# A change to a kernel

A Trainium2 kernel in raw Bass. Each change is traced through the code before it is run; then its result is given, and at the end why.

## The inputs

From the reference program:

~~~python
D_MODEL = 1024
BATCH = 1
SEQ = 128
DEPTH = 2
DEC_BATCH = 1
DEC_SEQ = 512
PAST_LEN = 128
GRID_W = 64
N_EVEN = (DEPTH + 1) // 2
N_ODD = DEPTH // 2
RET_WIDTH = 3 * D_MODEL // 4
RET_DV = 128
RET_HEADS = RET_WIDTH // RET_DV
RET_DK = 128
RET_CHUNK = 128
ROPE_BASE = 10000.0
FNET_WIDTH = D_MODEL // 4
FNET_GROUPS = 4
FNET_GDIM = FNET_WIDTH // FNET_GROUPS
AB_IN = 2 * RET_HEADS * RET_DK + 2 * RET_WIDTH + FNET_WIDTH
AB_MIX = RET_WIDTH + FNET_WIDTH
CONV_K = 31
PEER_HEADS = 8
PEER_NKEYS = 128
PEER_EXPERTS = PEER_NKEYS * PEER_NKEYS
PEER_TOPK = 16
PEER_DQ = 256
PEER_DQH = PEER_DQ // 2
PEER_BLOCK = 128
EPS = 1e-6
GN_EPS = 1e-5
kernel_name = "hybrid_retention_fnet_conformer_peer_diffusion_step"
F32 = jnp.float32
_drawn_inputs = setup_inputs
def setup_inputs(seed: int = 0) -> dict:
    key = jax.random.key(seed)
    ks = jax.random.split(key, 32)
    def nrm(k, shape, scale):
        return jax.random.normal(k, shape, F32) * scale
    D = D_MODEL
    decay_base = jnp.asarray(np.log(2.0 ** (5.0 + np.arange(RET_HEADS)) - 1.0), F32)
    return {
        "x_prompt": nrm(ks[0], (BATCH, SEQ, D), 1.0),
        "x_sample": nrm(ks[1], (DEC_BATCH, DEC_SEQ, D), 1.0),
        "state_ret_fwd": nrm(ks[2], (DEC_BATCH, N_EVEN, RET_HEADS, RET_DK, RET_DV), 1.0),
        "state_ret_bwd": nrm(ks[3], (DEC_BATCH, N_EVEN, RET_HEADS, RET_DK, RET_DV), 1.0),
        "c": nrm(ks[4], (DEC_BATCH, D), 1.0),
        "c_ctx": nrm(ks[5], (D,), 1.0),
        "norm_gain": 1.0 + nrm(ks[6], (DEPTH, 2, D), 0.02),
        "final_gain": 1.0 + nrm(ks[7], (D,), 0.02),
        "ada_w": nrm(ks[8], (DEPTH, D, 6 * D), 0.5 * D ** -0.5),
        "ada_b": nrm(ks[9], (DEPTH, 6 * D), 0.02),
        "ab_w_in": nrm(ks[10], (N_EVEN, D, AB_IN), D ** -0.5),
        "ab_w_out": nrm(ks[11], (N_EVEN, AB_MIX, D), AB_MIX ** -0.5),
        "ret_decay_fwd": decay_base[None, :] + nrm(ks[12], (N_EVEN, RET_HEADS), 0.05),
        "ret_decay_bwd": decay_base[None, :] + nrm(ks[13], (N_EVEN, RET_HEADS), 0.05),
        "conv_w_in": nrm(ks[14], (N_ODD, D, 2 * D), D ** -0.5),
        "conv_dw_w": nrm(ks[15], (N_ODD, CONV_K, D), CONV_K ** -0.5),
        "conv_dw_b": nrm(ks[16], (N_ODD, D), 0.02),
        "conv_ln_g": 1.0 + nrm(ks[17], (N_ODD, D), 0.02),
        "conv_ln_b": nrm(ks[18], (N_ODD, D), 0.02),
        "conv_w_out": nrm(ks[19], (N_ODD, D, D), D ** -0.5),
        "peer_w_q": nrm(ks[20], (DEPTH, D, PEER_HEADS * PEER_DQ), D ** -0.5),
        "peer_sub_keys": nrm(ks[21], (DEPTH, PEER_HEADS, 2, PEER_NKEYS, PEER_DQH), PEER_DQH ** -0.5),
        "peer_u": nrm(ks[22], (DEPTH, PEER_EXPERTS, D), D ** -0.5),
        "peer_v": nrm(ks[23], (DEPTH, PEER_EXPERTS, D), PEER_HEADS ** -0.5),
    }
def setup_inputs(seed=0):
    import zlib
    import numpy as np
    out = dict(_drawn_inputs(seed))
    spreads = {}
    factors = {'final_gain': 2.87, 'conv_dw_b': 6.812, 'conv_ln_g': 8.0, 'conv_ln_b': 8.0}
    for name, (base, spread) in spreads.items():
        noise = np.random.default_rng([zlib.crc32(name.encode()), seed]).standard_normal(out[name].shape)
        drawn = base * np.exp(spread * noise) if base else spread * noise
        out[name] = __import__('jax').numpy.asarray(drawn.astype(out[name].dtype))
    for name, factor in factors.items():
        out[name] = (out[name] * factor).astype(out[name].dtype)
    return out
~~~

## The kernel

This version passes the check below. Parts that the changes do not touch are left out, as marked.

~~~python
from contextlib import ExitStack
import numpy as np
import concourse.bass as bass
from concourse import mybir
F32 = mybir.dt.float32
U32 = mybir.dt.uint32
ALU = mybir.AluOpType
ACT = mybir.ActivationFunctionType
AX = mybir.AxisListType
P = 128
D = 1024
KT = D // P
BLOCKS = 5
LATENT = BLOCKS - 1
T = BLOCKS * P
# ... lines 16 to 18 left out
RW = HEADS * DK
HALF = RW // 2
TAPS = 31
PAD = TAPS // 2
UW = (P + 2 * PAD) + (LATENT * P + 2 * PAD)
YW = UW - 2 * PAD
LAT_Y = P + 2 * PAD
PHEADS = 8
TOPK = 16
NKEYS = 128
EXPERTS = NKEYS * NKEYS
AHEAD = 2
# ... lines 31 to 33 left out
PE_TILES = 2
NQ = BLOCKS * PHEADS
# ... lines 36 to 38 left out
LAYERS = 2
C_IDENT, C_IOTA, C_POS = 0, 128, 144
C_REL, C_MASK = 148, 404
C_ROPE = 660
# ... lines 43 to 46 left out
def constants():
# ... lines 48 to 60 left out
    for half, pos in enumerate((tok // GRID_W, tok % GRID_W)):
        ang = pos.astype(np.float32)[:, :, None] * freqs
        for which, fn in enumerate((np.cos, np.sin)):
            for b in range(LATENT):
                at = C_ROPE + which * LATENT * 64 + b * 64 + half * nf
# ... lines 66 to 80 left out
class Count:
    def __init__(self, sem):
        self.sem, self.base, self.n = sem, 0, 0
    def mark(self, ins):
        ins.then_inc(self.sem, 1)
        self.n += 1
        return self.n
    def now(self):
        return self.base + self.n
# ... lines 90 to 94 left out
def program(nc, x_in, cond_t, norm_gain, final_gain, ada_w, ada_b, ada_fix_in, ab_w_in, ab_w_out, decays, states,
            conv_w_in, conv_cols, conv_w_out, peer_w_q, keys_t, peer_u, peer_v, const, dft,
            y_out, new_states, mod_rows):
    ctx = ExitStack()
    with ctx:
# ... lines 100 to 105 left out
        x = sb("x", [P, BLOCKS, D])
        work = sb("work", [P, 5120 + (NQ + AHEAD) * 256])
        hT_t = sb("hT", [P, KT * T])
        bc = sb("bc", [P, 6, D])
# ... lines 110 to 117 left out
        dots = sb("dots", [P, 2, TOPK])
        bank = ctx.enter_context(nc.psum_tensor("bank", [P, 8, 512], F32))
        ident = keep[:, C_IDENT:C_IDENT + P]
        iota = keep[:, C_IOTA:C_IOTA + TOPK]
# ... lines 122 to 128 stand in the diff
        v_tok = work[:, 5 * RW:10 * RW].rearrange("p (b n) -> p b n", b=BLOCKS)
        gates = work[:, 10 * RW:15 * RW].rearrange("p (b n) -> p b n", b=BLOCKS)
        qT = work[:, 15 * RW:20 * RW].rearrange("p (h t) -> p h t", h=HEADS)
        dft_p = work[:, 20 * RW:20 * RW + 512]
# ... lines 133 to 135 left out
        bcf = bc[:, :, :].rearrange("p a d -> p (a d)")
        s_b = bcf[:, 0:4 * RW].rearrange("p (c n) -> p c n", c=LATENT)
# ... lines 138 to 140 left out
        rope = diagf[:, RW:RW + 2 * LATENT * 64].rearrange("p (w b c f) -> p w b c f", w=2, b=LATENT, c=2)
# ... lines 142 to 161 left out
        warm = sb("warm", [P, 5])
        u_pad = work[:, 0:KT * UW].rearrange("p (k t) -> p k t", k=KT)
        y_conv = work[:, KT * UW:KT * (UW + YW)].rearrange("p (k t) -> p k t", k=KT)
        w0 = KT * (UW + YW)
        sig = [work[:, w0 + i * T:w0 + (i + 1) * T] for i in range(2)]
# ... lines 167 to 204 left out
        ada_sums = sem("ada_sums")
        ada_taken = sem("ada_taken")
        rows_ready = sem("rows_ready")
        rows_out = sem("rows_out")
        ab_in = per_stage("ab_in", 5)
        gate_in = per_stage("gate_in", 4)
# ... lines 211 to 216 left out
        x_done = per_stage("x_done", 4)
# ... lines 218 to 233 left out
        ret_turned = sem("ret_turned"); retT_ready = sem("retT_ready")
        states_in = sem("states_in"); states_out = sem("states_out"); x_back = sem("x_back")
        conv_in = sem("conv_in"); glu_sums = sem("glu_sums"); sig_ready = sem("sig_ready")
        u_ready = sem("u_ready"); conv_ready = sem("conv_ready")
# ... lines 238 to 243 left out
        out_sums = per_stage("out_sums", LAYERS)
        out_taken = per_stage("out_taken", LAYERS)
# ... lines 246 to 257 left out
        block_out = per_stage("block_out", LAYERS)
        passed_v = sem("passed_v"); passed_a = sem("passed_a"); passed_p = sem("passed_p")
        y_ready = sem("y_ready"); y_stored = sem("y_stored")
        def tall(w, c0, n):
            return w[:, c0:c0 + n].rearrange("(k p) n -> p k n", p=P)
        def slot(s, n):
            return ring[:, s * 4096:s * 4096 + KT * n].rearrange("p (k n) -> p k n", k=KT)
        chunks = []
        def chunk(parts, s, done, after=None):
            chunks.append((parts, s, done, after))
            return len(chunks) - 1
        CH = 512
        ADA = 6 * D // CH
        ada_c = [chunk([(slot(c % 4, CH), tall(ada_w[0], c * CH, CH))], c % 4, (ada_sums, c + 1)) for c in range(ADA)]
        ab_c = [chunk([(slot(c % 2, HALF), tall(ab_w_in, c * HALF, HALF))], c % 2, (proj, 5 * c + 5))
# ... lines 273 to 284 stand in the diff
            landed_at.append((slot_in[s], so_far[s]))
        def arrived(eng, c):
            eng.wait_ge(*landed_at[c])
# ... lines 288 to 299 left out
        segs = [(0, P, 0, PAD, 0), (P, LATENT * P, LAT_Y, P + 3 * PAD, 1)]
# ... lines 301 to 321 left out
        def part(i, n):
            return slice(i * n, (i + 1) * n) if isinstance(i, int) else bass.ds(i * n, n)
        block = ctx.enter_context(nc.Block())
# ... lines 325 to 331 stand in the diff
                    for par in range(2):
                        h = h2 * 2 + par
                        sp.wait_ge(wq_sums[l], h * 2 - 2)
                        sp.dma_start(wide_w[par], peer_w_q[l][:, bass.ds(h * QC, QC)].rearrange("(k p) n -> p k n", p=P))\
# ... lines 336 to 338 left out
                sp.wait_ge(wq_sums[0], 2 * PHEADS)
                for j in range(2):
                    sp.dma_start(wide_w[j], tall(ada_w[1], j * QC, QC)).then_inc(w_in[j], 16)
                with sp.Fori(1, ADA2 // 2) as j2:
                    for par in range(2):
                        j = j2 * 2 + par
                        sp.wait_ge(ada2_sums, j - 1)
                        sp.dma_start(wide_w[par], ada_w[1][:, bass.ds(j * QC, QC)].rearrange("(k p) n -> p k n", p=P))\
                            .then_inc(w_in[par], 16)
                        sp.wait_ge(ada2_raw, j)
                        sp.dma_start(mod_rows[1][:, bass.ds(j * QC - 2 * QC, QC)], ada_raw[par]).then_inc(ada2_out[par], 16)
                for par in range(2):
                    j = ADA2 - 2 + par
                    sp.wait_ge(ada2_raw, j + 2)
                    sp.dma_start(mod_rows[1][:, j * QC:(j + 1) * QC], ada_raw[par]).then_inc(ada2_out[par], 16)
                for par in range(2):
                    sp.wait_ge(ada2_out[par], 16 * (ADA2 // 2 + 1))
                sp.dma_start(ada_fix[:, 0, :], mod_rows[1].rearrange("c (r n) -> (c r) n", n=P)).then_inc(ada2_in, 16)
                sp.dma_start(ada_fix[:, 1:4, :], ada_fix_in.rearrange("a p n -> p a n")).then_inc(ada2_in, 16)
            last_in_slot = {}
            for c, (parts, s, done, after) in enumerate(chunks):
                if c == before_cin:
                    peer_weights(0)
                if s in last_in_slot:
                    sp.wait_ge(*chunks[last_in_slot[s]][2])
                if after:
                    sp.wait_ge(*after)
                last_in_slot[s] = c
                for dst, src in parts:
                    sp.dma_start(dst, src).then_inc(slot_in[s], 16)
            peer_weights(1)
            for b in range(BLOCKS):
                sp.wait_ge(y_ready, b + 1)
                sp.dma_start(y_out[b * P:(b + 1) * P, :], peer_out[:, b, :]).then_inc(y_stored, 16)
            sp.wait_ge(y_stored, 16 * BLOCKS)
            sp.wait_ge(states_out, 32)
        @block.gpsimd
        def _(pool):
# ... lines 377 to 379 left out
            load(rows, ada_b[0:1, :].to_broadcast([2, 6 * D]), loaded)
            load(keep[:, :], const[:, 0:C_KEEP], loaded)
            load(gain_rows, norm_gain[:, 0:2 * D].to_broadcast([2, 2 * D]), loaded)
# ... lines 383 to 386 left out
            def norm_rows(s):
                l, sub = s // 2, s % 2
                for kind in range(2):
                    for i, r in enumerate((3 * sub + 1, 3 * sub)):
                        load(bc[:, 2 * i + kind, :], mod_rows[l, kind:kind + 1, r * D:(r + 1) * D].to_broadcast([P, D]), ab_in[s])
            def gate_rows(s):
                l, sub = s // 2, s % 2
# ... lines 394 to 404 stand in the diff
            load(dft_p, const[:, C_DFTF:C_DFTF + 512], even_consts)
            pool.wait_ge(state_ready, 5)
            for i in range(2):
# ... lines 408 to 411 left out
            load(x[:, :, :], x_in.rearrange("(b p) d -> p b d", p=P), x_back)
            norm_rows(1)
            for l in range(LAYERS):
# ... lines 415 to 421 stand in the diff
                    pool.wait_ge(x_done[1], BLOCKS)
                    gate_rows(2)
                    pool.wait_ge(tap_used, PE_TILES * TAPS)
                    norm_rows(3)
                pool.wait_ge(x_done[2 * l], BLOCKS)
                gate_rows(2 * l + 1)
# ... lines 428 to 430 left out
                pool.wait_ge(out_sums[l], 2 * BLOCKS)
# ... lines 432 to 454 left out
            pool.wait_ge(x_done[3], BLOCKS)
            load(bc[:, 0, :], final_gain.to_broadcast([P, D]), ab_in[4])
        @block.tensor
        def _(pe):
            def mm(out, lhsT, rhs, start, stop, **kw):
                return nc.tensor.matmul(out, lhsT, rhs, start=start, stop=stop, **kw)
            pe.wait_ge(cond_ready, 1)
            for c in range(ADA):
                arrived(pe, ada_c[c])
                if c >= 4:
                    pe.wait_ge(ada_taken, c - 3)
                for k in range(KT):
                    last = mm(bank[0:2, c % 4, :], cond[:, k, :], slot(c % 4, CH)[:, k, :], k == 0, k == KT - 1)
                last.then_inc(ada_sums, 1)
            def turn(s):
                for b in range(BLOCKS):
# ... lines 471 to 473 left out
                    b0 = 2 * (b % 4)
                    for k in range(KT):
                        last = nc.tensor.transpose(bank[:, b0 + k // 4, (k % 4) * P:(k % 4 + 1) * P],
# ... lines 477 to 490 stand in the diff
                def queries(h, par):
                    pe.wait_ge(w_in[par], (h + (2 - par)) * 8 + l * (PHEADS + ADA2) * 8)
                    for half in range(2):
# ... lines 494 to 497 left out
                        for k in range(KT):
                            mm(bank[:, b0, :], w[:, k, :], hT[:, k, 0:512], k == 0, k == KT - 1)
                        for k in range(KT):
                            last = mm(bank[:, b0 + 1, 0:P], w[:, k, :], hT[:, k, 512:T], k == 0, k == KT - 1)
                        last.then_inc(wq_sums[l], 1)
                def ada_chunk(j, par):
                    pe.wait_ge(w_in[par], (j + (2 - par)) * 8 + PHEADS * 8)
                    pe.wait_ge(ada2_raw, j + 1)
                    for k in range(KT):
                        last = mm(bank[0:2, 7, 0:QC], cond[:, k, :], wide_w[par][:, k, :], k == 0, k == KT - 1)
                    last.then_inc(ada2_sums, 1)
                def score(h):
                    for s in range(2):
                        last = mm(bank[:, 4, s * P:(s + 1) * P], qcur[:, s, :],
# ... lines 512 to 522 left out
                def open_block(b):
                    pe.wait_ge(block_out[l], b + 1)
# ... lines 525 to 536 left out
                def sums(b, h):
                    n = b * PHEADS + h
                    for k in range(TOPK):
                        pe.wait_ge(diag_ready[l], n * TOPK + k + 1)
                        pe.wait_ge(v_in[k % V_RING], (l * NQ * 2 + n * 2 + k // V_RING + 1) * 16)
                        for half in range(2):
                            last = mm(bank[:, half, :], diag[:, k, :],
# ... lines 544 to 564 left out
                        two_heads(b, h2, (ada, ada))
                    two_heads(b, PHEADS // 2 - 1, (ada, ada))
                for b, what in ((ADA2 // PHEADS, ada), (BLOCKS - 1, None)):
                    two_heads(b, 0, (what, what), opens=True)
# ... lines 569 to 574 stand in the diff
                if b == 0:
                    arrived(pe, ab_c[c])
                if i >= 4:
                    pe.wait_ge(*takes[i - 4])
                for k in range(KT):
                    last = mm(bank[:, i % 4, 0:HALF], hT[:, k, b * P:(b + 1) * P], slot(c % 2, HALF)[:, k, :],
# ... lines 581 to 596 left out
            for c in range(2):
                pe.wait_ge(*takes[36 + 2 * c])
                pe.wait_ge(*takes[37 + 2 * c])
                for t0, n, bk in ((0, 512, 2 * c), (512, P, 2 * c + 1)):
                    for k in range(KT):
                        last = mm(bank[:, bk, 0:n], slot(0, 256)[:, k, c * P:(c + 1) * P], hT[:, k, t0:t0 + n],
# ... lines 603 to 606 left out
            for b in range(BLOCKS):
                pe.wait_ge(fT_ready, 2)
                for c in range(2):
                    last = mm(bank[:, b, c * 256:(c + 1) * 256] if b < 4 else bank[:, 4, c * 256:(c + 1) * 256],
# ... lines 611 to 614 left out
            dft_s = ring[:, 4096:8192].rearrange("p (w b n) -> p w b n", w=2, b=LATENT)
            for c in range(2):
                for w in range(2):
                    for b in range(LATENT):
                        mm(bank[:, c, :], fmix[:, b + 1, c, w, :], dft_s[:, w, b, :], w + b == 0, w == 1 and b == LATENT - 1)
                for w in range(2):
                    last = mm(bank[:, 2 + c, 0:P], fmix[:, 0, c, w, :], dft_p[:, 256 + w * P:256 + (w + 1) * P], w == 0, w == 1)
            last.then_inc(fseq_sums, 1)
            pe.wait_ge(fseq_ready, 1)
            for what, j in order:
# ... lines 625 to 630 stand in the diff
                        last = mm(bank[:, h // 3, (h % 3) * P:(h % 3 + 1) * P], kz[j % 2][:, h * P:(h + 1) * P],
                                  v_tok[:, b, h * P:(h + 1) * P], True, True)
                    last.then_inc(upd_sums, 1)
                    continue
                b = j
                tok = slice(b * P, (b + 1) * P)
                pe.wait_ge(state_ready, {0: 5, 1: 5, 2: 6, 3: 7, 4: 8}[b])
# ... lines 638 to 643 stand in the diff
                if b:
                    for h in range(HEADS):
                        at = slice((h % 3) * P, (h % 3 + 1) * P)
                        mm(bank[:, 4 + h // 3, at], qT[:, h, tok], s_f[:, h * P:(h + 1) * P], True, True)
                        mm(bank[:, 6 + h // 3, at], qT[:, h, tok], s_b[:, b - 1, h * P:(h + 1) * P], True, True)
                pe.wait_ge(att_ready, b + 1)
                for h in range(HEADS):
# ... lines 651 to 663 stand in the diff
            for f in range(KT):
                if f % 2 == 0:
                    arrived(pe, cin_c[f // 2])
                if f >= 2:
                    pe.wait_ge(u_ready, f - 1)
                w = slot(f // 2, CH)
                for part in range(2):
                    at = part * 256 + (f % 2) * P
                    for t0, n, _, _, kind in segs:
                        for k in range(KT):
# ... lines 674 to 682 stand in the diff
                        last = mm(bank[:, 2 * i + kind, 0:n], taps[:, tap, :], u_pad[:, f, u0 - PAD + tap:u0 - PAD + tap + n],
                                  tap == 0, tap == TAPS - 1)
                    last.then_inc(tap_used, 1)
            for f in range(KT):
                if f < KT - PE_TILES:
                    pe.wait_ge(conv_ready, f + 1)
                else:
                    pe.wait_ge(pe_y, PE_TILES)
                for t0, n, y0, _, kind in segs:
                    last = mm(bank[:, 4 + kind, 0:n], mean_w, y_conv[:, f, y0:y0 + n], f == 0, f == KT - 1)
            last.then_inc(ln_mean, 1)
            for f in range(KT):
                pe.wait_ge(sq_ready, f + 1)
                for t0, n, _, _, kind in segs:
# ... lines 697 to 703 stand in the diff
        def _(act):
            def f(out, in_, func=ACT.Copy, **kw):
                return nc.scalar.activation(out, in_, func, **kw)
# ... lines 707 to 718 left out
            for d in range(2):
                for h in range(HEADS):
                    last = f(e_rel[d][:, h * P:(h + 1) * P], rel[:, d * P:(d + 1) * P], ACT.Exp,
# ... lines 722 to 729 stand in the diff
                    dst = h_tok[:, b, :] if s < 4 else hT_t[:, b * D:(b + 1) * D]
                    last = f(dst, x[:, b, :], ACT.Square, accum_out=tok_ss[:, b:b + 1])
                last.then_inc(squares, 1)
                act.wait_ge(mean_sq, s + 1)
                f(tok_rs[:, 0:BLOCKS], tok_ss[:, 0:BLOCKS], ACT.Sqrt).then_inc(roots, 1)
            def take_turned(s):
                for b in range(BLOCKS):
                    act.wait_ge(h_turned[s], b + 1)
                    b0 = 2 * (b % 4)
                    f(hT[:, :, b * P:(b + 1) * P], bank[:, b0:b0 + 2, :].rearrange("p b (k t) -> p (b k) t", k=4))\
                        .then_inc(hT_ready[s], 1)
            def peer(l):
                norm(2 * l + 1)
                take_turned(2 * l + 1)
                q4 = qP[:, 0:NQ * 256].rearrange("p (b f t) -> p b f t", b=BLOCKS, f=2 * PHEADS)
                def take_queries(h):
                    for half in range(2):
# ... lines 747 to 749 left out
                        at = slice(ft, ft + 1) if isinstance(ft, int) else bass.ds(ft, 1)
                        f(q4[:, 0:4, at, :], bank[:, b0, :].rearrange("p (b o t) -> p b o t", b=4, o=1))
                        f(q4[:, 4, at, :], bank[:, b0 + 1, 0:P].unsqueeze(1)).then_inc(q_ready[l], 1)
# ... lines 753 to 786 left out
                def close(b):
                    apart(act, passed_a, v_free[l], TOPK + (b + 1) * PHEADS * TOPK)
                    f(peer_out[:, part(b, 1), :].rearrange("p b d -> p (b d)"),
# ... lines 790 to 799 stand in the diff
                    if takes[i][0] is taken_a:
                        act.wait_ge(proj, i + 1)
                        if c < 2 and i >= 2:
                            act.wait_ge(qk_turned, i - 1)
                        cc = (c % 2) * HALF
                        dst = (rot[i % 2] if c < 2 else k_tok[:, b, cc:cc + HALF] if c < 4 else
                               v_tok[:, b, cc:cc + HALF] if c < 6 else gates[:, b, cc:cc + HALF])
# ... lines 807 to 821 left out
            for c in range(2):
                f(hT[:, 6 + c, P:T], bank[:, c, :])
                last = f(hT[:, 6 + c, 0:P], bank[:, 2 + c, 0:P])
            last.then_inc(fseq_ready, 1)
            for b in range(BLOCKS):
                act.wait_ge(ret_var, b + 1)
                f(hstat[:, 2, :], hstat[:, 1, :], ACT.Sqrt).then_inc(ret_root, 1)
                act.wait_ge(ret_turned, b + 1)
                f(hT[:, 0:6, b * P:(b + 1) * P].rearrange("p (b h) t -> p b h t", b=2), banks3(2)).then_inc(retT_ready, 1)
            peer(0)
            norm(2)
            take_turned(2)
            for t in range(KT):
                act.wait_ge(glu_sums, t + 1)
                if t >= 2:
                    act.wait_ge(u_ready, t - 1)
                for t0, n, _, _, kind in segs:
                    last = f(sig[t % 2][:, t0:t0 + n], bank[:, 4 * (t % 2) + 2 + kind, 0:n], ACT.Sigmoid)
                last.then_inc(sig_ready, 1)
            for i in range(PE_TILES):
                t = KT - PE_TILES + i
                for tap in range(TAPS):
                    if i:
                        act.wait_ge(tap_used, (i - 1) * TAPS + tap + 1)
                    f(taps[:, tap, :], ident, scale=cols[:, t, tap:tap + 1]).then_inc(tap_diag, 1)
# ... lines 847 to 861 left out
            for t in range(KT):
                act.wait_ge(normed, t + 1)
                for t0, n, y0, _, kind in segs:
                    last = f(hT[:, t, t0:t0 + n], y_conv[:, t, y0:y0 + n], ACT.Silu,
# ... lines 866 to 868 left out
            norm(4)
        @block.vector
        def _(v):
            def step(ins):
                dve.mark(ins)
                v.wait_ge(dve.sem, dve.now())
            step(v.memset(zero_t[:, :], 0.0))
            v.wait_ge(loaded, 16 * 5)
            step(v.tensor_scalar(dec_t[1], dec_t[0], -1.0, None, ALU.mult))
            v.tensor_tensor(dec_t[1], dec_t[1], dec_t[0], ALU.max).then_inc(dec_ax, 1)
            v.wait_ge(dec_e, 1)
            v.tensor_scalar(dec_t[2], dec_t[1], 1.0, None, ALU.add).then_inc(dec_u, 1)
# ... lines 881 to 887 left out
            step(v.tensor_tensor(ctmp, ctmp, dec_t[2], ALU.mult))
            v.tensor_tensor(lg, rtmp, ctmp, ALU.add).then_inc(lg_ready, 1)
            v.wait_ge(exps_ready, 1)
            for d in range(2):
                e3 = e_rel[d].rearrange("p (h i) -> p h i", h=HEADS)
                m3 = mask[:, d * P:(d + 1) * P].unsqueeze(1).to_broadcast([P, HEADS, P])
                step(v.tensor_tensor(e3, e3, m3, ALU.mult))
# ... lines 895 to 912 stand in the diff
                    .then_inc(mean_sq, 1)
                v.wait_ge(roots, s + 1)
                step(v.reciprocal(tok_rs[:, 0:BLOCKS], tok_rs[:, 0:BLOCKS]))
            def norm(s):
                rsqrt_mean(s)
                v.wait_ge(ab_in[s], 64)
                for b in range(BLOCKS):
                    kind = min(b, 1)
# ... lines 921 to 940 stand in the diff
                norm(2 * l + 1)
                own = Count(peer_steps[l])
                v.memset(dots[:, :, :], 0.0).then_inc(u_free[l], U_RING)
                v.memset(warm[:, 0:1], 0.0).then_inc(v_free[l], TOPK)
                v.memset(warm[:, 1:2], 0.0).then_inc(block_out[l], 1)
                if l == 0:
                    v.memset(warm[:, 2:3], 0.0).then_inc(ada2_raw, 1)
                    for i in range(2):
                        v.memset(warm[:, 3 + i:4 + i], 0.0).then_inc(ada2_out[i], 16)
                v.wait_ge(hT_ready[2 * l + 1], BLOCKS)
                own.mark(v.memset(qP[:, NQ * 256:], 0.0))
                def settle():
                    apart(v, passed_v, own.sem, own.now())
                def choose(m):
                    apart(v, passed_v, scores[l], m + 1)
                    sc = [bank[:, 4, s * P:(s + 1) * P] for s in range(2)]
                    for s in range(2):
                        own.mark(v.max(side_v[:, s, 0:8], sc[s]))
                    settle()
                    for s in range(2):
                        own.mark(v.match_replace(left[:, s, :], side_v[:, s, 0:8], sc[s], LOWEST))
                    for s in range(2):
                        ins = v.max_index(side_i[:, s, 0:8], side_v[:, s, 0:8], sc[s])
                        if s:
                            ins.then_inc(scores_read[l], 1)
                        else:
                            own.mark(ins)
                    settle()
                    for s in range(2):
                        own.mark(v.max(side_v[:, s, 8:16], left[:, s, :]))
                    settle()
                    for s in range(2):
                        own.mark(v.max_index(side_i[:, s, 8:16], side_v[:, s, 8:16], left[:, s, :]))
# ... lines 974 to 1004 left out
                    at = slice(m * TOPK, (m + 1) * TOPK) if isinstance(m, int) else bass.ds(m * TOPK, TOPK)
# ... lines 1006 to 1015 left out
                def two_heads(b, h2, what, first):
                    for par in range(2):
                        n = b * PHEADS + h2 * 2 + par
                        own.loop(n * per + before)
                        for k in range(TOPK):
# ... lines 1021 to 1023 left out
                            v.scalar_tensor_tensor(out=row, in0=row, scalar=1.0,
                                                   in1=h_tok[:, (slice(b, b + 1) if isinstance(b, int) else bass.ds(b, 1)), :]
                                                   .rearrange("p b d -> p (b d)"),
                                                   op0=ALU.mult, op1=ALU.mult,
                                                   accum_out=dots[:, par, k:k + 1]).then_inc(u_free[l], 1)
                        apart(v, passed_v, gelu_ready[l], n + 1)
                        v.tensor_tensor(wgt, act16, g_all[:, part(n, TOPK)], ALU.mult).then_inc(wgt_ready[l], 1)
# ... lines 1031 to 1033 left out
                if l == 0:
                    v.wait_ge(ada2_in, 32)
                    t = ada_fix[:, 0, :]
                    step(v.tensor_tensor(t, t, ada_fix[:, 1, :], ALU.add))
                    step(v.tensor_tensor(t, t, ada_fix[:, 2, :], ALU.add))
                    v.tensor_tensor(t, t, ada_fix[:, 3, :], ALU.mult).then_inc(ada2_fixed, 1)
                v.wait_ge(gate_in[2 * l + 1], 32)
                for b in range(BLOCKS):
                    v.wait_ge(block_out[l], b + 2)
# ... lines 1043 to 1049 stand in the diff
                    continue
                v.wait_ge(proj, i + 1)
                if c < 2 and i >= 2:
                    v.wait_ge(qk_turned, i - 1)
# ... lines 1054 to 1057 left out
                for j, op in ((0, ALU.subtract), (1, ALU.add)):
                    if j == 0 and takes[i][1] > 1:
                        v.wait_ge(taken_v, takes[i][1] - 1)
                    for ax in range(2):
                        dve.mark(v.tensor_tensor(dst6[:, ax, j], src6[:, ax, j], cos[ax], ALU.mult))
                        dve.mark(v.tensor_tensor(rt[:, ax], src6[:, ax, 1 - j], sin[ax], ALU.mult))
                    v.wait_ge(dve.sem, dve.now())
                    for ax in range(2):
                        ins = v.tensor_tensor(dst6[:, ax, j], dst6[:, ax, j], rt[:, ax], op)
                        if j == 1 and ax == 1:
                            ins.then_inc(taken_v, 1)
                        else:
                            dve.mark(ins)
                    if j == 0:
                        v.wait_ge(dve.sem, dve.now())
# ... lines 1073 to 1075 left out
            def scaled_k(j):
# ... lines 1077 to 1080 left out
                v.tensor_tensor(kz[j % 2].rearrange("p (h e) -> p h e", h=HEADS),
                                k_tok[:, b, :].rearrange("p (h e) -> p h e", h=HEADS), z, ALU.mult).then_inc(kz_ready, 1)
            scaled_k(0)
            for what, j in order:
                if what == "u":
# ... lines 1086 to 1091 left out
                    else:
# ... lines 1093 to 1096 left out
                        step(v.tensor_tensor(heads3(new), heads3(old), wide(g), ALU.mult))
                        v.tensor_tensor(heads3(new), heads3(new), banks3(0), ALU.add).then_inc(state_ready, 1)
# ... lines 1099 to 1102 left out
                v.tensor_tensor(heads3(att), banks3(0), heads3(decay), ALU.mult).then_inc(att_ready, 1)
# ... lines 1104 to 1107 left out
                else:
                    dve.mark(v.tensor_tensor(heads3(o1), banks3(4), wide(xi_zeta[:, XI_F, :]), ALU.mult))
                    step(v.tensor_tensor(heads3(o2), banks3(6), wide(xi_zeta[:, XI_B, :]), ALU.mult))
                    step(v.tensor_tensor(o1, o1, o2, ALU.add))
                    v.tensor_tensor(heads3(o1), banks3(2), heads3(o1), ALU.add).then_inc(ret_taken, 1)
# ... lines 1113 to 1115 left out
                step(v.tensor_reduce(hstat[:, 0, :], o3, AX.X, ALU.add))
                step(v.tensor_scalar(hstat[:, 0, :], hstat[:, 0, :], 1.0 / DK, None, ALU.mult))
                step(v.tensor_tensor(o3, o3, hstat[:, 0, :].unsqueeze(2).to_broadcast([P, HEADS, DK]), ALU.subtract))
                step(v.tensor_tensor(o2, o1, o1, ALU.mult))
                step(v.tensor_reduce(hstat[:, 1, :], q3, AX.X, ALU.add))
                v.tensor_scalar(hstat[:, 1, :], hstat[:, 1, :], 1.0 / DK, GN_EPS, ALU.mult, ALU.add).then_inc(ret_var, 1)
                v.wait_ge(ret_root, b + 1)
                step(v.reciprocal(hstat[:, 3, :], hstat[:, 2, :]))
# ... lines 1124 to 1130 stand in the diff
            v.wait_ge(conv_in, 16)
            dve.mark(v.memset(mean_w, 1.0 / D))
            for a, n in ((0, PAD), (P + PAD, 2 * PAD), (UW - PAD, PAD)):
# ... lines 1134 to 1155 stand in the diff
                        if tap == 0:
                            dve.mark(v.tensor_scalar(y_conv[:, f, :], src, w, cols[:, f, TAPS:TAPS + 1], ALU.mult, ALU.add))
                            continue
                        v.wait_ge(dve.sem, dve.now() - (tap < TAPS - 1 or f == t))
                        ins = v.scalar_tensor_tensor(out=y_conv[:, f, :], in0=src, scalar=w, in1=y_conv[:, f, :],
                                                     op0=ALU.mult, op1=ALU.add)
                        if tap == TAPS - 1:
                            ins.then_inc(conv_ready, 1)
                        else:
                            dve.mark(ins)
                            continue
            v.wait_ge(ln_mean, 1)
            for f in range(KT):
                for t0, n, y0, _, kind in segs:
                    last = v.tensor_tensor(y_conv[:, f, y0:y0 + n], y_conv[:, f, y0:y0 + n], bank[:, 4 + kind, 0:n], ALU.subtract)
                    if kind == 0:
                        dve.mark(last)
                last.then_inc(centred, 1)
            v.wait_ge(sq_used, KT)
            for t0, n, _, _, kind in segs:
                last = v.tensor_scalar(ln_rs[:, t0:t0 + n], bank[:, 6 + kind, 0:n], GN_EPS, None, ALU.add)
                if kind == 0:
                    dve.mark(last)
# ... lines 1179 to 1181 left out
            v.wait_ge(centred, KT)
            for f in range(KT):
                for t0, n, y0, _, kind in segs:
                    last = v.tensor_tensor(y_conv[:, f, y0:y0 + n], y_conv[:, f, y0:y0 + n], ln_rs[:, t0:t0 + n], ALU.mult)
# ... lines 1186 to 1192 stand in the diff
            for b in range(BLOCKS):
                v.scalar_tensor_tensor(out=peer_out[:, b, :], in0=x[:, b, :], scalar=tok_rs[:, b:b + 1],
                                       in1=bc[:, 0, :], op0=ALU.mult, op1=ALU.mult).then_inc(y_ready, 1)
_INS = ["x_in", "cond_t", "norm_gain", "final_gain", "ada_w", "ada_b", "ada_fix_in", "ab_w_in", "ab_w_out", "decays", "states",
        "conv_w_in", "conv_cols", "conv_w_out", "peer_w_q", "keys_t", "peer_u", "peer_v", "const", "dft"]
def kernel(**a):
# ... lines 1199 to 1202 left out
    ones, none = np.ones(D, np.float32), np.zeros(D, np.float32)
# ... lines 1204 to 1207 left out
    laid = {
# ... lines 1209 to 1213 left out
        "ab_w_in": a["ab_w_in"][0], "ab_w_out": a["ab_w_out"][0],
# ... lines 1215 to 1218 left out
        "conv_w_out": a["conv_w_out"][0],
        "peer_w_q": a["peer_w_q"],
        "keys_t": a["peer_sub_keys"].transpose(0, 4, 1, 2, 3).reshape(LAYERS, P, -1),
        "peer_u": a["peer_u"].reshape(-1, D), "peer_v": a["peer_v"].reshape(-1, D),
# ... lines 1223 to 1232 left out
    mod = nc.dram_tensor("mod_rows", (LAYERS, 2, 6 * D), F32, kind="Internal").ap()
# ... lines 1234 to 1237 left out
~~~

## The check

Each version is built for the chip and then run in the instruction-level simulator with its race detector on. The run must end, and the outputs must be finite and agree with the reference within bounds. A version can fail by a data race, a semaphore race, a deadlock, NaN or inf, wrong values, a read of memory that it has not written, or a refusal by the build. The simulator fills memory that was never written with NaN and refuses most reads of bytes that still belong to an earlier tile.

## Change 1, to the kernel above

~~~diff
--- before.py
+++ after.py
@@ -122,7 +122,7 @@
         pos = [keep[:, C_POS + i:C_POS + i + 1] for i in range(4)]
         hT = hT_t[:, :].rearrange("p (k t) -> p k t", k=KT)
         h_tok = work[:, 0:BLOCKS * D].rearrange("p (b d) -> p b d", b=BLOCKS)
-        rows = work[0:2, 0:6 * D]
+        rows = work[0:2, 9728:9728 + 6 * D]
         gain_rows = hT_t[0:2, 0:2 * D]
         cond = stat[:, 0:2 * KT].rearrange("p (k c) -> p k c", k=KT)
         k_tok = work[:, 0:5 * RW].rearrange("p (b n) -> p b n", b=BLOCKS)
@@ -273,12 +273,12 @@
                 for c in range(8)]
         f_c = chunk([(slot(0, 256), tall(ab_w_in, 8 * HALF, 256))], 0, (f_proj, 2))
         dft_c = chunk([(ring[:, 4096:8192].rearrange("p (w b n) -> p w b n", w=2, b=LATENT), dft)], 1, (fseq_sums, 1))
-        wo0_c = [chunk([(slot(c, CH), tall(ab_w_out, c * CH, CH))], c, (out_sums[0], 5 * c + 5)) for c in range(2)]
+        wo0_c = [chunk([(slot(c, CH), tall(ab_w_out, c * CH, CH))], c, (out_sums[0], 2 * BLOCKS - 1 + c)) for c in range(2)]
         cin_c = [chunk([(slot(c, CH)[:, :, 256 * i:256 * i + 256], tall(conv_w_in, i * D + 256 * c, 256))
                         for i in range(2)], c, (glu_sums, 2 * c + 2),
-                       (block_out[0], BLOCKS + 1)) for c in range(4)]
+                       (ab_in[2], 64)) for c in range(4)]
         before_cin = cin_c[0]
-        wo1_c = [chunk([(slot(c, CH), tall(conv_w_out, c * CH, CH))], c, (out_sums[1], 5 * c + 5)) for c in range(2)]
+        wo1_c = [chunk([(slot(c, CH), tall(conv_w_out, c * CH, CH))], c, (out_sums[1], 2 * BLOCKS - 1 + c)) for c in range(2)]
         landed_at, so_far = [], [0] * 4
         for parts, s, _, _ in chunks:
             so_far[s] += 16 * len(parts)
@@ -325,7 +325,7 @@
         @block.sync
         def _(sp):
             def peer_weights(l):
-                sp.wait_ge(out_sums[l], BLOCKS)
+                sp.wait_ge(out_sums[l], 2 * BLOCKS - 1)
                 for h in range(2):
                     sp.dma_start(wide_w[h], tall(peer_w_q[l], h * QC, QC)).then_inc(w_in[h], 16)
                 with sp.Fori(1, PHEADS // 2) as h2:
@@ -394,11 +394,11 @@
                 for kind in range(2):
                     r = 3 * sub + 2
                     load(bc[:, 4 + kind, :], mod_rows[l, kind:kind + 1, r * D:(r + 1) * D].to_broadcast([P, D]), gate_in[s])
-            pool.wait_ge(rows_ready, 1)
-            nc.gpsimd.dma_start(mod_rows[0], rows).then_inc(rows_out, 16)
-            pool.wait_ge(rows_out, 16)
-            norm_rows(0)
-            gate_rows(0)
+            for i, at in enumerate((slice(0, 2 * D), slice(2 * D, 6 * D))):
+                pool.wait_ge(rows_ready, i + 1)
+                nc.gpsimd.dma_start(mod_rows[0][:, at], rows[:, at]).then_inc(rows_out, 16)
+                pool.wait_ge(rows_out, 16 * (i + 1))
+                (norm_rows, gate_rows)[i](0)
             pool.wait_ge(h_ready[0], BLOCKS)
             for dst, i in ((s_f, 0), (s_b[:, LATENT - 1, :], 1)):
                 load(dst.rearrange("p (h e) -> p h e", h=HEADS), states[i].rearrange("h d e -> d h e"), states_in)
@@ -415,7 +415,7 @@
                 if l == 1:
                     pool.wait_ge(ada2_fixed, 1)
                     nc.gpsimd.dma_start(mod_rows[1].rearrange("c (r n) -> (c r) n", n=P), ada_fix[:, 0, :]).then_inc(rows_out, 16)
-                    pool.wait_ge(rows_out, 32)
+                    pool.wait_ge(rows_out, 48)
                     pool.wait_ge(block_out[0], BLOCKS + 1)
                     norm_rows(2)
                     load(cols, conv_cols, conv_in)
@@ -477,14 +477,12 @@
                                                    h_tok[:, b, k * P:(k + 1) * P], ident)
                     last.then_inc(h_turned[s], 1)
                 pe.wait_ge(hT_ready[s], BLOCKS)
-            def project_out(l, cs, ready):
-                for g, (c, b) in enumerate((c, b) for c in range(2) for b in range(BLOCKS)):
+            def project_out(l, b, cs, banks):
+                for c in range(2):
                     if b == 0:
                         arrived(pe, cs[c])
-                    if g >= 4:
-                        pe.wait_ge(out_taken[l], g - 3)
                     for k in range(KT):
-                        last = mm(bank[:, g % 4, :], hT[:, k, b * P:(b + 1) * P], slot(c, CH)[:, k, :], k == 0, k == KT - 1)
+                        last = mm(bank[:, banks[c], :], hT[:, k, b * P:(b + 1) * P], slot(c, CH)[:, k, :], k == 0, k == KT - 1)
                     last.then_inc(out_sums[l], 1)
             def peer(l):
                 turn(2 * l + 1)
@@ -569,6 +567,7 @@
                     with pe.Fori(1, PHEADS // 2 - 1) as h2:
                         two_heads(b, h2, (what, what))
                     two_heads(b, PHEADS // 2 - 1, (what, None), next_front=b < BLOCKS - 1)
+            pe.wait_ge(ada_taken, ADA)
             turn(0)
             def project(i):
                 c, b = items[i]
@@ -625,6 +624,8 @@
                 if what == "u":
                     b = updates[j][1]
                     pe.wait_ge(kz_ready, j + 1)
+                    if j > 5:
+                        pe.wait_ge(out_taken[0], 2 * (j - 5))
                     if j >= 1:
                         pe.wait_ge(state_ready, j)
                     for h in range(HEADS):
@@ -638,6 +639,8 @@
                 pe.wait_ge(states_in, 32)
                 if b:
                     pe.wait_ge(retT_ready, b)
+                if b > 1:
+                    pe.wait_ge(out_taken[0], 2 * (b - 1))
                 for h in range(HEADS):
                     last = mm(bank[:, h // 3, (h % 3) * P:(h % 3 + 1) * P], kT[:, h, tok], qT[:, h, tok], True, True)
                 last.then_inc(att_sums, 1)
@@ -651,13 +654,16 @@
                     last = mm(bank[:, 2 + h // 3, (h % 3) * P:(h % 3 + 1) * P], att[:, h * P:(h + 1) * P],
                               v_tok[:, b, h * P:(h + 1) * P], True, True)
                 last.then_inc(ret_sums, 1)
+                if b:
+                    project_out(0, b - 1, wo0_c, (0, 1))
                 pe.wait_ge(ret_ready, b + 1)
                 for h in range(HEADS):
                     last = nc.tensor.transpose(bank[:, 2 + h // 3, (h % 3) * P:(h % 3 + 1) * P],
                                                gates[:, b, h * P:(h + 1) * P], ident)
                 last.then_inc(ret_turned, 1)
             pe.wait_ge(retT_ready, BLOCKS)
-            project_out(0, wo0_c, None)
+            pe.wait_ge(out_taken[0], 2 * LATENT)
+            project_out(0, LATENT, wo0_c, (0, 1))
             pe.wait_ge(out_taken[0], 2 * BLOCKS)
             peer(0)
             turn(2)
@@ -674,9 +680,9 @@
                             last = mm(bank[:, 4 * (f % 2) + 2 * part + kind, 0:n], w[:, k, at:at + P],
                                       hT[:, k, t0:t0 + n], k == 0, k == KT - 1)
                 last.then_inc(glu_sums, 1)
-            pe.wait_ge(u_ready, KT)
             for i in range(PE_TILES):
                 f = KT - PE_TILES + i
+                pe.wait_ge(u_ready, f + 1)
                 for tap in range(TAPS):
                     pe.wait_ge(tap_diag, i * TAPS + tap + 1)
                     for t0, n, _, u0, kind in segs:
@@ -697,7 +703,10 @@
                     last = mm(bank[:, 6 + kind, 0:n], mean_w, sq[f % 2][:, t0:t0 + n], f == 0, f == KT - 1)
                 last.then_inc(sq_used, 1)
             pe.wait_ge(swish_ready, KT)
-            project_out(1, wo1_c, None)
+            for b in range(BLOCKS):
+                if b >= 2:
+                    pe.wait_ge(out_taken[1], 2 * b - 2)
+                project_out(1, b, wo1_c, (b % 2 * 2, b % 2 * 2 + 1))
             pe.wait_ge(out_taken[1], 2 * BLOCKS)
             peer(1)
         @block.scalar
@@ -722,8 +731,6 @@
                              scale=lg[:, d * HEADS + h:d * HEADS + h + 1])
             last.then_inc(exps_ready, 1)
             def norm(s):
-                if s == 0:
-                    act.wait_ge(rows_out, 16)
                 for b in range(BLOCKS):
                     if s:
                         act.wait_ge(x_done[s - 1], b + 1)
@@ -790,10 +797,11 @@
                       bank[:, 0:2, :].rearrange("p b d -> p (b d)")).then_inc(block_out[l], 1)
                 peer_loops(act, l, two_heads)
                 if l == 0:
-                    act.wait_ge(rows_out, 32)
+                    act.wait_ge(rows_out, 48)
                 close(BLOCKS - 1)
             norm(0)
             take_turned(0)
+            act.wait_ge(rows_out, 32)
             for i in range(len(items) + 1):
                 if i < len(items):
                     c, b = items[i]
@@ -895,18 +903,6 @@
             step(v.tensor_tensor(decay, e_rel[0], e_rel[1], ALU.add))
             for i in (ZETA_F, ZETA_B):
                 step(v.tensor_scalar(xi_zeta[:, i, :], xi_zeta[:, i, :], DK ** -0.5, None, ALU.mult))
-            for c in range(ADA):
-                v.wait_ge(ada_sums, c + 1)
-                r = rows[:, c * CH:(c + 1) * CH]
-                v.tensor_tensor(r, bank[0:2, c % 4, :], r, ALU.add).then_inc(ada_taken, 1)
-            v.wait_ge(ada_taken, ADA)
-            for sub in range(2):
-                r = rows[:, (3 * sub + 1) * D:(3 * sub + 2) * D]
-                last = v.scalar_tensor_tensor(out=r, in0=r, scalar=1.0, in1=gain_rows[:, sub * D:(sub + 1) * D],
-                                              op0=ALU.add, op1=ALU.mult)
-                if sub == 0:
-                    dve.mark(last)
-            last.then_inc(rows_ready, 1)
             def rsqrt_mean(s):
                 v.wait_ge(squares, s + 1)
                 v.tensor_scalar(tok_ss[:, 0:BLOCKS], tok_ss[:, 0:BLOCKS], 1.0 / D, EPS, ALU.mult, ALU.add)\
@@ -921,20 +917,29 @@
                     step(v.scalar_tensor_tensor(out=h_tok[:, b, :], in0=x[:, b, :], scalar=tok_rs[:, b:b + 1],
                                                 in1=bc[:, kind, :], op0=ALU.mult, op1=ALU.mult))
                     v.tensor_tensor(h_tok[:, b, :], h_tok[:, b, :], bc[:, 2 + kind, :], ALU.add).then_inc(h_ready[s], 1)
-            def add_projection(l):
-                v.wait_ge(gate_in[2 * l], 32)
-                if l == 0:
-                    v.wait_ge(x_back, 16)
-                for g, (c, b) in enumerate((c, b) for c in range(2) for b in range(BLOCKS)):
-                    v.wait_ge(out_sums[l], g + 1)
+            def gated(b):
+                return v_tok[:, b, 0:CH], gates[:, b, 0:CH]
+            def gate_projection(b):
+                if b == 0:
+                    v.wait_ge(gate_in[0], 32)
+                v.wait_ge(ret_turned, b + 1)
+                for c in range(2):
+                    v.wait_ge(out_sums[0], 2 * b + c + 1)
+                    v.tensor_tensor(gated(b)[c], bank[:, c, :], bc[:, 4 + min(b, 1), c * CH:(c + 1) * CH], ALU.mult)\
+                        .then_inc(out_taken[0], 1)
+                v.wait_ge(out_taken[0], 2 * b + 2)
+            def add_projection():
+                v.wait_ge(gate_in[2], 32)
+                for g, (b, c) in enumerate((b, c) for b in range(BLOCKS) for c in range(2)):
+                    v.wait_ge(out_sums[1], g + 1)
                     v.tensor_tensor(prod[g % 2], bank[:, g % 4, :], bc[:, 4 + min(b, 1), c * CH:(c + 1) * CH], ALU.mult)\
-                        .then_inc(out_taken[l], 1)
-                    v.wait_ge(out_taken[l], g + 1)
+                        .then_inc(out_taken[1], 1)
+                    v.wait_ge(out_taken[1], g + 1)
                     xs = x[:, b, c * CH:(c + 1) * CH]
                     ins = v.tensor_tensor(xs, xs, prod[g % 2], ALU.add)
                     if c == 1:
-                        ins.then_inc(x_done[2 * l], 1)
-                        v.wait_ge(x_done[2 * l], b + 1)
+                        ins.then_inc(x_done[2], 1)
+                        v.wait_ge(x_done[2], b + 1)
                     else:
                         step(ins)
             def peer(l):
@@ -1043,7 +1048,25 @@
                     step(v.tensor_tensor(peer_out[:, b, :], peer_out[:, b, :], bc[:, 4 + min(b, 1), :], ALU.mult))
                     v.tensor_tensor(x[:, b, :], x[:, b, :], peer_out[:, b, :], ALU.add).then_inc(x_done[2 * l + 1], 1)
                     v.wait_ge(x_done[2 * l + 1], b + 1)
-            norm(0)
+            for c in range(ADA):
+                if c == ADA - 3:
+                    norm(0)
+                v.wait_ge(ada_sums, c + 1)
+                r = rows[:, c * CH:(c + 1) * CH]
+                v.tensor_tensor(r, bank[0:2, c % 4, :], r, ALU.add).then_inc(ada_taken, 1)
+                if (c + 1) * CH in (2 * D, 5 * D):
+                    sub = (c + 1) * CH // (3 * D)
+                    r = rows[:, (3 * sub + 1) * D:(3 * sub + 2) * D]
+                    v.wait_ge(ada_taken, c + 1)
+                    ins = v.scalar_tensor_tensor(out=r, in0=r, scalar=1.0, in1=gain_rows[:, sub * D:(sub + 1) * D],
+                                                 op0=ALU.add, op1=ALU.mult)
+                    if sub == 0:
+                        ins.then_inc(rows_ready, 1)
+                    else:
+                        dve.mark(ins)
+            v.wait_ge(ada_taken, ADA)
+            v.wait_ge(dve.sem, dve.now())
+            v.memset(warm[:, 0:1], 0.0).then_inc(rows_ready, 1)
             rt = rot_t.rearrange("p (c h f) -> p c h f", c=2, h=3)
             for i, (c, b) in enumerate(items):
                 if takes[i][0] is not taken_v:
@@ -1124,7 +1147,19 @@
                 step(v.tensor_tensor(o3, o3, hstat[:, 3, :].unsqueeze(2).to_broadcast([P, HEADS, DK]), ALU.mult))
                 v.tensor_tensor(gates[:, b, :], gates[:, b, :], o1, ALU.mult).then_inc(ret_ready, 1)
                 v.wait_ge(ret_ready, b + 1)
-            add_projection(0)
+                if b:
+                    gate_projection(b - 1)
+            gate_projection(LATENT)
+            v.wait_ge(x_back, 16)
+            for b in range(BLOCKS):
+                for c in range(2):
+                    xs = x[:, b, c * CH:(c + 1) * CH]
+                    ins = v.tensor_tensor(xs, xs, gated(b)[c], ALU.add)
+                    if c == 1:
+                        ins.then_inc(x_done[0], 1)
+                        v.wait_ge(x_done[0], b + 1)
+                    else:
+                        dve.mark(ins)
             peer(0)
             norm(2)
             v.wait_ge(hT_ready[2], BLOCKS)
@@ -1134,22 +1169,23 @@
                 last = v.memset(u_pad[:, :, a:a + n], 0.0)
                 dve.mark(last)
             v.wait_ge(dve.sem, dve.now())
-            def glu(t):
-                for f in (t, t + 1):
-                    v.wait_ge(sig_ready, f + 1)
-                    for t0, n, _, u0, kind in segs:
-                        last = v.tensor_tensor(u_pad[:, f, u0:u0 + n], bank[:, 4 * (f % 2) + kind, 0:n],
-                                               sig[f % 2][:, t0:t0 + n], ALU.mult)
-                        if kind == 0:
-                            dve.mark(last)
-                    last.then_inc(u_ready, 1)
+            def glu(f):
+                v.wait_ge(sig_ready, f + 1)
+                for t0, n, _, u0, kind in segs:
+                    last = v.tensor_tensor(u_pad[:, f, u0:u0 + n], bank[:, 4 * (f % 2) + kind, 0:n],
+                                           sig[f % 2][:, t0:t0 + n], ALU.mult)
+                    if kind == 0:
+                        dve.mark(last)
+                last.then_inc(u_ready, 1)
+            between = {(0, 11): 2, (0, 21): 3, (2, 1): 4, (2, 11): 5, (2, 21): 6, (4, 1): 7}
+            glu(0)
+            glu(1)
             for t in range(0, KT - PE_TILES, 2):
-                glu(t)
-                if t + 2 == KT - PE_TILES:
-                    glu(t + 2)
                 v.wait_ge(u_ready, t + 2)
                 v.wait_ge(dve.sem, dve.now())
                 for tap in range(TAPS):
+                    if (t, tap) in between:
+                        glu(between[t, tap])
                     for f in (t, t + 1):
                         src = u_pad[:, f, tap:tap + YW]
                         w = cols[:, f, tap:tap + 1]
@@ -1186,7 +1222,7 @@
                     if kind == 0:
                         dve.mark(last)
                 last.then_inc(normed, 1)
-            add_projection(1)
+            add_projection()
             peer(1)
             rsqrt_mean(4)
             v.wait_ge(ab_in[4], 16)
~~~

### Trace

1. The diff in order:
 - `rows` moves to work[0:2, 9728:15872].
 - `wo0_c`/`wo1_c` are released at out_sums 9 and 10; `cin_c` waits on ab_in[2] 64; `peer_weights` waits on out_sums 9.
 - Pool sends mod_rows[0] in two DMAs (rows_ready 1, 2; rows_out 16, 32; later 48).
 - `project_out` becomes per block, with a bank pair as argument.
 - PE waits ada_taken 12 before `turn(0)`.
 - The "u" items and attention blocks gain out_taken[0] waits; layer-0 projections go into banks 0, 1 inside the retention loop.
 - The conv taps wait u_ready f+1; layer 1 projects in pairs of banks.
 - ACT drops its first rows_out wait and takes one at 32 later.
 - DVE runs `norm(0)` inside the ADA loop, gains `gated`, `gate_projection` and a final add, and interleaves `glu`.

2. Does the new `rows` fit and stay clear of `h_tok`? work has 5120 + 42*256 = 15872 columns and 9728 + 6144 = 15872. `h_tok` is 0:5120. With RW = 768, `gates` is 7680:11520, `qT` 11520:15360 and `dft_p` 15360:15872, so those overlap `rows`. ACT reaches the item loop only after `act.wait_ge(rows_out, 32)`. Pool loads `dft_p` after its own wait for 32. The places of `rot` and `e_rel` are left out.

3. ADA loop. ADA = 12. At c=3, (c+1)*512 = 2048, sub = 0, rows[D:2D] is scaled after ada_taken 4, and rows_ready becomes 1. At c=9, 5120 gives sub = 1 and rows[4D:5D]. Before c=9 `norm(0)` waits ab_in[0] 64, which Pool supplies after rows_out 16. PE at c=11 needs ada_taken 8, already there, so no cycle forms. Could hT be overwritten before `gain_rows` is read at c=9? The transposes follow `pe.wait_ge(ada_taken, ADA)`, and DVE counts 10 to 12 come at or after that read's neighbours: 11 and 12 are issued after the read, and VectorE is strict FIFO by the Trainium skill's tensor-engine page. ACT writes hT only after h_turned. Closed.

4. rows_ready reaches 2 by the `warm` memset, which follows ada_taken 12 and the dve wait; only DVE raises it. rows_out ends at 48 in both later waits. ACT's square pass for s=0 needs x; the line that loads x first is left out.

5. Ring release. The out_sums order is now (b0,c0), (b0,c1), ..., (b4,c0) = 9, (b4,c1) = 10. Slot 0 is free at 9 and slot 1 at 10, which the constants say. `cin_c` on ab_in[2] 64: Pool issues `norm_rows(2)` after `pool.wait_ge(block_out[0], BLOCKS + 1)`, so the old condition is implied. `peer_weights(0)` is issued on SP ahead of it, so ada2_fixed can come.

6. Order of retention items. PE uses banks 0, 1 for updates (`bank[:, h // 3, ...]`), for attention, and now for the projection. The wait `{0: 5, 1: 5, 2: 6, 3: 7, 4: 8}[b]` must both be reachable and free banks 0, 1 from any earlier update before attention writes them. It therefore gives the updates in front of each block: u0..u4, b0, b1, u5, b2, u6, b3, u7, b4. u5 also alters the forward state `s_f`, which b1's matmul must read first.

7. Trip b=0: attention in banks 0, 1, no projection. Trip b=1: attention, `att_ready` 2, output in banks 2, 3, then `project_out(0, 0, wo0_c, (0, 1))`. Attention in banks 0, 1 has been read by then, which att_ready closes; hT of block 0 is covered by retT_ready 1. PE then waits ret_ready 2 and transposes into banks 2, 3.

8. Next PE item is u5, j=5. What makes it wait for DVE to read projection 0? `if j > 5:` is false for j=5. The remaining waits are kz_ready 6 and state_ready 5. state_ready 5 was already required by b0. The call that makes kz number 5 is in left-out lines, but `scaled_k(0)` stands before the loop and kz has two buffers, which points to one-ahead production, during u4.

9. DVE side in trip b=1: `ret_ready` 2 is raised, then `gate_projection(0)` waits ret_turned 1 and out_sums 1, 2, and reads `bank[:, c, :]`, c = 0, 1, raising out_taken[0] to 2. PE needs only ret_ready 2, raised before those reads. So u5's matmuls into banks 0, 1 are not ordered behind these reads.

10. Does kz rescue u6? u6 follows b2, which put projection 1 into banks 0, 1; its reads raise out_taken to 4. The wait is 2*(6-5) = 2, already met inside b2 by `2 * (b - 1)` = 2. One-ahead kz 6 is made in u5, before `gate_projection(1)`. u7 likewise waits 4 where 6 is the count needed. The update guards are one block short all along; the block guards (2, 4, 6) are right.

11. Is the clash real on the chip? The Trainium skill's PSUM page says a TensorE write and a VectorE read of one bank and quadrant at once raise `PSUM_COLLISION`, with no arbitration. Even without overlap, the update sums could replace the projection before it is read.

12. `gated(b)`: v_tok of block b-1 is last read by its update, and DVE takes u5 before writing block 1's gated half in trip b=2. The gates half waits ret_turned b+1, so the transposes have read it. Closed.

13. Layer 1: blocks 0..4 use banks 0,1 / 2,3 in turn; b=2 waits out_taken 2, b=4 waits 6. DVE's g%4 gives the same banks. Sound.

14. Conv: `glu` 2..7 are placed so u_ready is 2, 4 (by (0,21)) and 6 (by (2,21)) at t = 0, 2, 4. The extra dve mark only makes the following now()-1 waits cover more tap results. PE taps for f=6 use banks 0, 1 after u_ready 7, f=7 banks 2, 3 after 8. Closed.

15. Weighing: one fault stands, the missing order between update u5 (then u6, u7) writing banks 0, 1 and `gate_projection` reading them. It sits on every schedule as an unordered pair, unless a left-out line makes kz late. The race detector should report it before wrong values appear. The forecast is a data race in PSUM.

Verdict before the run: it fails with a data race (chance of passing: 10 in 100).

### Result

The version failed with a data race.

~~~text
PsumBankConflict: PSUM bank conflict (core 0): DVE READ(bank) and the earlier PE WRITE(bank) both use PSUM bank 0, partitions 0-31, and nothing orders them: the earlier instruction is PE instruction #675 and engine DVE is only synchronized with PE instructions through #658.
Prior Instruction I-2795 :  PE Matmult out=[dt.float32@bank_set+256:[[4096, 128], [1, 128]]] in=[dt.float32@work_set+4864:[[15872, 128], [1, 128]], dt.float32@ring_set+12544:[[16384, 128], [1, 128]]] start_tensor_calc=True stop_tensor_calc=True tile_size=(128, 128) tile_position=(0, 0) 
Current Instruction I-12343 : DVE TensorTensor wait:S[out_sums0]>=1 out=[dt.float32@work_set+3840:[[15872, 128], [1, 512]]] in=[dt.float32@bank_set:[[4096, 128], [1, 512]], dt.float32@bc_set+4096:[[6144, 128], [1, 512]]] op=AluOpType.mult  update:S[out_taken0]++1
~~~

## Trying a fix

Steps 8 to 10 found it: PE #675 is u5's h=2 matmul (work_set+4864 is `v_tok` block 1), and the DVE read waiting `out_sums0` >= 1 is `gate_projection(0)`. The guard must start at j=5 and count 2*(j-4), mending u6 and u7 too.

~~~diff
--- before.py
+++ after.py
@@ -625,6 +625,6 @@
                     b = updates[j][1]
                     pe.wait_ge(kz_ready, j + 1)
-                    if j > 5:
-                        pe.wait_ge(out_taken[0], 2 * (j - 5))
+                    if j >= 5:
+                        pe.wait_ge(out_taken[0], 2 * (j - 4))
                     if j >= 1:
                         pe.wait_ge(state_ready, j)
~~~

u5, u6 and u7 now wait for out_taken[0] 2, 4 and 6, the counts after `gate_projection` 0, 1 and 2. DVE raises them needing only out_sums and ret_turned that PE has already issued before each update, so no cycle forms. `v_tok` of block 1 is overwritten only after out_sums 3, behind u5. The remaining risk is a later fault, in the final add or the interleaved conv, that this one hid. Chance of passing: 84 in 100.

The patched version passed the check.

The run confirms that the data race on banks 0 and 1 is gone and that nothing it hid fails the check; the patched version was not run on a chip. The patch cures the fault and gives up only the overlap of u5, u6 and u7 with those reads. The forecast's "needing only out_sums and ret_turned" is false: `gate_projection(0)` also waits gate_in[0] 32, for loads that Pool issues in `gate_rows(0)` ahead of its own wait for h_ready[0], so still no cycle forms.

## Why change 1 failed

The deciding rule is the Trainium skill's PSUM page: a TensorE write and a VectorE read of one bank and quadrant must be ordered. Before the change, layer 0 projected after the retention loop, behind `pe.wait_ge(retT_ready, BLOCKS)`, so no update followed it into banks 0 and 1. By that page an overlap on a chip raises `PSUM_COLLISION` with wrong reads, and u5 could also overwrite the projection first; not run.

The trace in hindsight. The trace's forecast was right; steps 8 and 9 decided it. Step 14 is false: "u_ready is 2, 4 (by (0,21)) and 6 (by (2,21)) at t = 0, 2, 4". `between` puts f=5 at (2, 11), which gives 6, and f=6 at (2, 21), which gives 7; at t=4 the count is 7, so the wait for t + 2 = 6 still passes. Step 12's "v_tok of block b-1 is last read by its update" does not hold for block 0: the reported u5 is block 1's, and `gate_projection(0)` overwrites that half of block 0 before u6 and u7, so the last reader of block 0 is the attention output of its own trip. `ret_turned` 1, which `gate_projection(0)` waits for, follows that output on PE, so the step's conclusion stands. Step 6 inferred the item order from the printed waits, since `order` is left out, and step 8 guessed the kz timing; the reported pair bears out u5 after projection 0 and shows that kz_ready did not order it. Step 10's short guards for u6 and u7 are gone in the patched version, which waits 4 and 6.

To carry over. When a matmul result is moved into PSUM banks that an interleaved loop already uses, list every later write to those banks and check that, on every trip from the first, something orders it behind the last read of the preceding result; where that is a wait in the loop, recount its first index and its count.
